# A change to a kernel

A Trainium2 kernel in raw Bass. Each change is traced through the code before it is run; then its result is given, and at the end why.

## The inputs

From the reference program:

~~~python
D_MODEL = 1024
BATCH = 1
SEQ = 512
DEPTH = 2
N_HEADS = 16
HEAD_DIM = 64
ATTN_WIDTH = N_HEADS * HEAD_DIM
DILATED_PATTERNS = ((128, 1), (512, 4), (2048, 16))
N_GROUPS = len(DILATED_PATTERNS)
FOX_Q_BLOCK = 128
ROT_DIM = HEAD_DIM // 4
ROPE_THETA = 500000.0
D_FF = -(-8 * D_MODEL // (3 * 256)) * 256
RMS_EPS = 1e-6
NEG_INF = -1e30
N_MIXERS = 2
N_A_LAYERS = (DEPTH + 1) // 2
N_B_LAYERS = DEPTH // 2
N_LRU = (DEPTH + 1) // 2
N_RET = DEPTH // 2
D_RNN = 3 * D_MODEL // 2
N_GATE_BLOCKS = 16
BLOCK_W = D_RNN // N_GATE_BLOCKS
CONV_W = 4
C_RG = 8.0
RET_HEADS = D_MODEL // 256
QK_HEAD = 256
V_HEAD = 2 * QK_HEAD
QK_DIM = RET_HEADS * QK_HEAD
V_DIM = RET_HEADS * V_HEAD
CHUNK = 128
ROPE_BASE = 10000.0
GN_EPS = 1e-5
_drawn_inputs = setup_inputs
def setup_inputs(seed=0):
    out = dict(first_inputs(seed))
    for name, value in second_inputs(seed + 1).items():
        if name != "x":
            out[name + "_2"] = value
    return out
def setup_inputs(seed=0):
    import zlib
    import numpy as np
    out = dict(_drawn_inputs(seed))
    spreads = {}
    factors = {'a_norm': 3.685, 'b_norm': 3.298, 'lru_b_a_2': 8.0, 'lru_b_x_2': 7.492}
    for name, (base, spread) in spreads.items():
        noise = np.random.default_rng([zlib.crc32(name.encode()), seed]).standard_normal(out[name].shape)
        drawn = base * np.exp(spread * noise) if base else spread * noise
        out[name] = __import__('jax').numpy.asarray(drawn.astype(out[name].dtype))
    for name, factor in factors.items():
        out[name] = (out[name] * factor).astype(out[name].dtype)
    return out
~~~

## The kernel

This version passes the check below. Parts that the changes do not touch are left out, as marked.

~~~python
from contextlib import ExitStack
import numpy as np
import concourse.bass as bass
from concourse import mybir
F32 = mybir.dt.float32
F32R = mybir.dt.float32r
ALU = mybir.AluOpType
ACT = mybir.ActivationFunctionType
AX = mybir.AxisListType
P = 128
T = 512
TB = T // P
D = 1024
DT = D // P
# ... lines 15 to 24 left out
PHASES = [("A", 72), ("AO", 8), ("F0", 44), ("D0", 22), ("BF", 1), ("B", 24), ("BO", 8), ("F1", 44),
          ("D1", 22), ("L", 24), ("LG", 8), ("LO", 12), ("R", 48), ("RO", 16)]
# ... lines 27 to 32 left out
VEC = {}
_n = 0
for _name, _count in [("a_norm", 8), ("ffn0", 8), ("b_norm", 8), ("ffn1", 8), ("final", 8), ("pre0", 8),
                      ("post0", 8), ("pre1", 8), ("conv0", LT), ("conv1", LT), ("conv2", LT), ("conv3", LT),
                      ("conv_b", LT), ("b_a", LT), ("b_x", LT), ("lam", LT), ("b_f", 1)]:
    VEC[_name] = _n
    _n += _count
NVEC = _n
# ... lines 41 to 45 left out
def program(nc, ws, x, vec, cst, sel, turn_a, turn_r, decay, post1, out):
    with ExitStack() as ctx:
        def sem(name):
            return ctx.enter_context(nc.semaphore(name))
# ... lines 50 to 57 left out
        R = sb("R", [P, DT, T])
        operand_at = top[0]
        XH = sb("XH", [P, DT, T], F32R)
        XL = sb("XL", [P, DT, T], F32R)
# ... lines 62 to 65 left out
        VC = sb("VC", [P, NVEC])
        GV = sb("GV", [P, 2, DT])
# ... lines 68 to 71 left out
        SQS = sb("SQS", [P, T])
# ... lines 73 to 93 left out
        A_O = a("A_O", [P, 4, 4, T])
# ... lines 95 to 113 left out
        XTOK = sb("XTOK", [P, TB, D], at=arena)
# ... lines 115 to 124 left out
        B_O = a("B_O", [P, DT, T])
# ... lines 126 to 155 left out
        L_O = sb("L_O", [P, DT, T], at=tmp)
# ... lines 157 to 171 left out
        R_ST = a("R_ST", [P, 64])
        base_qk = arena + 2 * 16 * T * 4
        OUT = sb("OUT", [P, TB, D], at=base_qk)
        GAIN = sb("GAIN", [P, D], at=base_qk + 16384)
        R_T = [sb("R_T1", [P, 2, T], at=base_qk + 16384), sb("R_T2", [P, 2, T], at=base_qk + 16384 + 4096)]
        PS = ctx.enter_context(nc.psum_tensor("PS", [P, 8, 512], F32))
        ident = CST[:, IDENT:IDENT + P]
        ones = CST[:, ONES:ONES + P]
        landed = [sem(f"landed{i}") for i in range(RING)]
# ... lines 181 to 189 stand in the diff
        sq_mul, sq_sum = sem("sq_mul"), sem("sq_sum")
        stat_done, rb_var, rb_std, rb_ready = sem("stat_done"), sem("rb_var"), sem("rb_std"), sem("rb_ready")
        tab_ready = sem("tab_ready")
        rot_a, rot_sh, rot_m, qk_ready, v_ready = (
            sem("rot_a"), sem("rot_sh"), sem("rot_m"), sem("qk_ready"), sem("v_ready"))
        s_done, max_done, nm_ready, p_ready = sem("s_done"), sem("max_done"), sem("nm_ready"), sem("p_ready")
        t_done, pt_copied, pv_done, o_copied = sem("t_done"), sem("pt_copied"), sem("pv_done"), sem("o_copied")
        st_turned, st_copied, st_step, st_exp, st_z = (
            sem("st_turned"), sem("st_copied"), sem("st_step"), sem("st_exp"), sem("st_z"))
        bc_done, bc_used, y_sum = sem("bc_done"), sem("bc_used"), sem("y_sum")
        g_ready, u_ready, sg_ready, gs_ready, ht_ready, hh_ready, hl_ready = (
            sem("g_ready"), sem("u_ready"), sem("sg_ready"), sem("gs_ready"), sem("ht_ready"), sem("hh_ready"),
            sem("hl_ready"))
        fz_done, lf_step, lf_exp, nc_ready, cb_done, cb_ready, dg_ready = (
            sem("fz_done"), sem("lf_step"), sem("lf_exp"), sem("nc_ready"), sem("cb_done"), sem("cb_ready"),
            sem("dg_ready"))
        bq_ready = sem("bq_ready")
        xr_ready, xc_ready, conv_step, ch_ready, cl_ready = (
            sem("xr_ready"), sem("xc_ready"), sem("conv_step"), sem("ch_ready"), sem("cl_ready"))
        lg_ready, lsg_ready, lgs_ready = sem("lg_ready"), sem("lsg_ready"), sem("lgs_ready")
        ls_step, ls_exp, ls_ready = sem("ls_step"), sem("ls_exp"), sem("ls_ready")
        sig_done, ae_done, q_done, sqrt_done, xs_done, ix_done, bt_done, h_done, y_done = (
            sem("sig_done"), sem("ae_done"), sem("q_done"), sem("sqrt_done"), sem("xs_done"), sem("ix_done"),
            sem("bt_done"), sem("h_done"), sem("y_done"))
        lo_copied, post_mul = sem("lo_copied"), sem("post_mul")
        rt_turned, rt_ready = sem("rt_turned"), sem("rt_ready")
        rr_step, rr_ready, rv_ready, rg_ready, rsg_ready, rgs_ready = (
            sem("rr_step"), sem("rr_ready"), sem("rv_ready"), sem("rg_ready"), sem("rsg_ready"), sem("rgs_ready"))
        rs_done, rpt_ready, ro_done, gn_step, gn_std, gn_ready, rn_ready, ry_ready, yt_done, yh_ready, yl_ready = (
            sem("rs_done"), sem("rpt_ready"), sem("ro_done"), sem("gn_step"), sem("gn_std"), sem("gn_ready"),
            sem("rn_ready"), sem("ry_ready"), sem("yt_done"), sem("yh_ready"), sem("yl_ready"))
        ss_done, fin_step, fin_std, o_scaled, o_ready, out_done = (
            sem("ss_done"), sem("fin_step"), sem("fin_std"), sem("o_scaled"), sem("o_ready"), sem("out_done"))
# ... lines 223 to 301 left out
        def stat(m, kind, h, blocks):
            half, g = A_BODIES[m]
            row = 4 * (3 * half + g)
            if isinstance(blocks, slice):
# ... lines 306 to 311 left out
        rr_bn, gn_r = sem("rr_bn"), sem("gn_r")
        e_done, st_hi, sel_ready = sem("e_done"), sem("st_hi"), sem("sel_ready")
        gv_ready, post_sq, fold_step = sem("gv_ready"), sem("post_sq"), sem("fold_step")
        front_done, front_used, v_half, r_part = sem("front_done"), sem("front_used"), sem("v_half"), sem("r_part")
        z_step = sem("z_step")
        spread_ready, ms_ready, mg_step, w_diff, w_exp, w_ready = (
            sem("spread_ready"), sem("ms_ready"), sem("mg_step"), sem("w_diff"), sem("w_exp"), sem("w_ready"))
# ... lines 319 to 331 left out
            if u < U["F0"]:
                hf, q = divmod(u - U["AO"], 4)
                return rows_of(U["AO"] + 4 * (q // 2) + 2 * hf, 256 * (q % 2))
            return [ws[u]]
        LANDED = []
        for u in range(UNITS):
            LANDED.append(16 * len(source(u)) + (LANDED[u - RING] if u >= RING else 0))
# ... lines 339 to 347 stand in the diff
                parts = source(u)
                for i, part in enumerate(parts):
                    slot = WR[:, u % RING, :]
                    if len(parts) == 2:
                        slot = slot[:, 512 * i:512 * i + 512].rearrange("p (k c) -> p k c", k=2)
                    sp.dma_start(slot, part).then_inc(landed[u % RING], 16)
            for tb in range(TB):
                sp.wait_ge(o_ready, 2 * tb + 2)
                sp.dma_start(out[tb * P:(tb + 1) * P, :], OUT[:, tb, :]).then_inc(out_done, 16)
            sp.wait_ge(out_done, 16 * TB)
        @block.tensor
        def _(pe):
            def unit(u, kpair, hi, lo, bank, first, last, stationary, ready=None):
                s = u % RING
                pe.wait_ge(lo_ready, u + 1)
                for kk in range(2):
# ... lines 364 to 366 left out
                    for o in range(4):
                        if stationary:
                            cols = slice(kk * T + o * P, kk * T + (o + 1) * P)
                            pairs = [(WH[:, s, cols], hi[:, k, :]), (WH[:, s, cols], lo[:, k, :]),
                                     (WL[:, s, cols], hi[:, k, :])]
                        else:
                            cols = slice(kk * T, (kk + 1) * T)
# ... lines 374 to 386 left out
            def statistics(s, bank, groups=()):
                pe.wait_ge(sq_sum, 7 * (s + 1) if s < 6 else 7 * s)
                mm = pe.matmul(PS[:, bank, :], ones, SQS[:, :], start=True, stop=True)
                for g in groups:
                    for b in range(TB):
                        mm = pe.matmul(PS[:, bank + 1, 4 * g + b:4 * g + b + 1], token_block(SQS[:, :], g, b),
                                       ones[:, 0:1], start=True, stop=True)
                mm.then_inc(stat_done, 1)
            def x_ready(v):
                def wait(k):
                    pe.wait_ge(x_hi, 8 * v + k + 1)
                    pe.wait_ge(x_lo, 8 * v + k + 1)
                return wait
            def attention(items, item0, own, values_ready, Q, K, V, PR, PT, forget):
                other = 4 - own
                N = len(items)
                for n in range(N + 3):
                    if n < N:
                        h, segs = items[n]
                        rows = slice(HD * (h % 2), HD * (h % 2) + HD)
# ... lines 407 to 427 left out
                    if 0 <= m < N:
                        h, segs = items[m]
                        rows = slice(HD * (h % 2), HD * (h % 2) + HD)
# ... lines 431 to 434 left out
                        if pair >= 2 and h % 2 == 0:
                            pe.wait_ge(o_copied, PAIR0[0] + pair - 1)
                        for qb, kbs, c in segs:
                            for j, kb in enumerate(kbs):
                                mm = pe.matmul(PS[rows, own + pair % 2, qb * P:(qb + 1) * P],
                                               V[:, kb, h * HD:(h + 1) * HD],
                                               PT[:, m % 2, c + j * P:c + (j + 1) * P],
# ... lines 442 to 454 stand in the diff
                pe.matmul(PS[:, bank + o, :], WH[:, s, cols], lo[:, k, :], start=False, stop=False)
                return pe.matmul(PS[:, bank + o, :], WL[:, s, cols], hi[:, k, :], start=False, stop=last)
            def pair_unit(u, k0, hi, lo, bank, first, last, ready=None):
                pe.wait_ge(lo_ready, u + 1)
                for kk in range(4):
                    if ready is not None:
                        ready(k0 + kk)
# ... lines 462 to 467 left out
            def value_unit(u, j, g, half, first, last):
                cols = WH[:, u % RING, :], WL[:, u % RING, :]
                for kk in range(2):
                    wh, wl = (c[:, kk * T:(kk + 1) * T] for c in cols)
                    for o in (2 * half, 2 * half + 1):
                        xh = token_block(XH[:, 2 * j + kk, :], g, o)
                        xl = token_block(XL[:, 2 * j + kk, :], g, o)
                        pe.matmul(PS[:, o, :], xh, wh, start=first and kk == 0, stop=False)
                        pe.matmul(PS[:, o, :], xh, wl, start=False, stop=False)
                        mm = pe.matmul(PS[:, o, :], xl, wh, start=False, stop=last and kk == 1)
                return mm
            def projected(m):
                u, g = U["A"] + 12 * m, A_BODIES[m][1]
                for n in range(4):
                    if n >= 2:
# ... lines 483 to 488 stand in the diff
                for j in range(4):
                    pe.wait_ge(lo_ready, u + 8 + j + 1)
                    if j == 0:
                        pe.wait_ge(rot_sh, 8 * m + 6)
                    mm = value_unit(u + 8 + j, j, g, 0, j == 0, j == 3)
                    if j == 3:
# ... lines 495 to 500 left out
            def attend(e):
# ... lines 502 to 504 left out
                if kind == "scores":
                    m, i, h, segs, _ = item_of(e)
                    rows = slice(HD * (h % 2), HD * (h % 2) + HD)
# ... lines 508 to 525 left out
                elif kind == "merge":
# ... lines 527 to 530 left out
                    rows, cols = slice(32 * g, 32 * g + 8), slice(t * P, (t + 1) * P)
# ... lines 532 to 541 left out
                if item_of(e - 3):
                    m, i, h, segs, n = item_of(e - 3)
                    rows = slice(HD * (h % 2), HD * (h % 2) + HD)
# ... lines 545 to 563 left out
            for q in range(4):
# ... lines 565 to 568 left out
                half_unit = pair_unit(U["AO"] + q, 0, XH, XL, FIRST_BANK[q % 2], True, True, x_ready(1))
# ... lines 570 to 575 left out
            for q in range(4):
                if q < 2:
                    pe.wait_ge(r_part, 6 + 2 * q)
                else:
                    pe.wait_ge(r_done, 8 + 2 * q - 2)
# ... lines 581 to 586 left out
            def swiglu(layer, v, s):
                f, dn = U[f"F{layer}"], U[f"D{layer}"]
                for j in range(11):
# ... lines 590 to 594 left out
                    group(f + 4 * j, 4, XH, XL, 4 if j % 2 == 0 else 0, ready=x_ready(v),
# ... lines 596 to 606 left out
            pe.wait_ge(r_done, 21)
            pe.wait_ge(lo_ready, u + 1)
            for k in range(DT):
                x_ready(3)(k)
                cols = slice(k * P, (k + 1) * P)
                pe.matmul(PS[:, 4, :], WH[:, u % RING, cols], XH[:, k, :], start=k == 0, stop=False)
                pe.matmul(PS[:, 4, :], WH[:, u % RING, cols], XL[:, k, :], start=False, stop=False)
                mm = pe.matmul(PS[:, 4, :], WL[:, u % RING, cols], XH[:, k, :], start=False, stop=k == DT - 1)
# ... lines 615 to 625 left out
            for half in range(2):
                u = U["B"] + 12 * half
                own, other = body_banks(half), 4 - body_banks(half)
                group(u, 4, XH, XL, own, between=None if half else {1: lambda: statistics(2, 6, (0,))})
# ... lines 630 to 634 left out
                group(u + 4, 4, XH, XL, other)
                pe.wait_ge(bq_ready, 8 * half + 4)
                group(u + 8, 4, XH, XL, own, stationary=False)
# ... lines 638 to 649 left out
            pe.wait_ge(sel_in, 16)
            for t in range(DT):
# ... lines 652 to 654 left out
            for d in range(2):
                if d:
                    pe.wait_ge(bc_used, 8)
                group(U["BO"] + 4 * d, 4, XH, XL, 4 * d, ready=x_ready(4))
            swiglu(1, 5, 3)
            def two_norms():
                pe.wait_ge(sq_sum, 42)
                pe.matmul(PS[:, 6, :], ones, SQS[:, :], start=True, stop=True).then_inc(stat_done, 1)
                pe.matmul(PS[:, 7, :], ones, L_X[:, 1, :], start=True, stop=True).then_inc(stat_done, 1)
            for j in range(3):
                if j:
                    pe.wait_ge(xr_ready, 4 * j)
                group(U["L"] + 8 * j, 4, XH, XL, 0, ready=x_ready(6),
# ... lines 668 to 671 left out
                group(U["L"] + 8 * j + 4, 4, XH, XL, 4)
            pe.wait_ge(xr_ready, 12)
            pe.wait_ge(lg_ready, 12)
            for j in range(4):
                pe.wait_ge(ch_ready, 3 * j + 3)
                pe.wait_ge(cl_ready, 3 * j + 3)
                for which in range(2):
# ... lines 679 to 683 left out
                    for o in range(3):
                        blocks = [(n, i) for n, (i, oo) in enumerate(GATE_BLOCKS) if oo == o]
                        for n, i in blocks:
                            cols = slice(n * P, (n + 1) * P)
# ... lines 688 to 697 left out
            def post_sums(a, b):
                pe.wait_ge(lo_copied, 1)
                for k in range(a, b):
                    pe.wait_ge(post_sq, k + 1)
                    mm = pe.matmul(PS[:, 0, :], ones, L_G[:, k, :], start=k == 0, stop=k == DT - 1)
# ... lines 703 to 714 left out
            for h in range(RH):
                u = U["R"] + 12 * h
                own, other = own_banks(h), 4 - own_banks(h)
                group(u, 4, XH, XL, own, ready=x_ready(7),
# ... lines 719 to 723 left out
                group(u + 4, 4, XH, XL, other, stationary=False)
                pe.wait_ge(rr_step, 4 * h + 4)
                group(u + 8, 4, XH, XL, own, stationary=False)
# ... lines 727 to 742 left out
            def residual_turned():
                pe.wait_ge(yl_ready, 16)
                pe.wait_ge(yh_ready, 16)
                for b in range(TB):
                    if b >= 2:
                        pe.wait_ge(rt_ready, b - 1)
                    for k in range(DT):
                        mm = pe.transpose(PS[:, 4 + 2 * (b % 2) + k // 4, (k % 4) * P:(k % 4 + 1) * P],
                                          R[:, k, b * P:(b + 1) * P], ident)
# ... lines 752 to 760 left out
        def _(act):
            halved = [0]
            def split(end):
                for u in range(halved[0], min(end, UNITS)):
                    s = u % RING
                    act.wait_ge(landed[s], LANDED[u])
                    nc.scalar.activation(WH[:, s, :], WR[:, s, :], ACT.Copy).then_inc(hi_ready, 1)
                halved[0] = max(halved[0], end)
            def build_x(v, version, gain, before, ks=range(DT)):
                for k in ks:
                    act.wait_ge(r_done, 8 * version + k + 1)
                    if k == ks[0]:
                        act.wait_ge(unit_used, before)
                    nc.scalar.activation(XH[:, k, :], R[:, k, :], ACT.Copy,
                                         scale=VC[:, VEC[gain] + k:VEC[gain] + k + 1]).then_inc(x_hi, 1)
# ... lines 776 to 784 stand in the diff
                    act.wait_ge(nm_ready, n + 1)
                    for qb, kbs, c in segs:
                        w = slice(c, c + P * len(kbs))
                        x = nc.scalar.activation(A_P[:, n % 3, w], A_P[:, n % 3, w], ACT.Exp, bias=stat(m, 0, h, qb),
                                                 accum_out=stat(m, 1, h, qb))
                    x.then_inc(p_ready, 1)
                elif ENTRIES[e][0] == "weights":
                    act.wait_ge(w_diff, 2 * ENTRIES[e][1] + 2)
                    nc.scalar.activation(A_W, A_W, ACT.Exp).then_inc(w_exp, 1)
                elif ENTRIES[e][0] == "turn":
                    act.wait_ge(front_done, FRONT[e] + 1)
                    nc.scalar.activation(A_WH[0:96, :], PS[0:96, S_BANK + FRONT[e] % 2, :], ACT.Copy).then_inc(st_hi, 1)
                elif ENTRIES[e][0] == "merge":
                    _, half, t, j = ENTRIES[e]
# ... lines 799 to 807 stand in the diff
                    split(u + i // 2 + 4)
                    if m == 0 and i == 7:
                        root(0, T + 12)
                    if m == 1 and i == 0:
                        for g in range(3):
                            rows = slice(32 * g, 32 * g + 8)
                            nc.scalar.activation(A_SR[rows, :].rearrange("p (h j) -> p h j", h=8),
                                                 CST[rows, IDENT + 32 * g:IDENT + 32 * g + 8].unsqueeze(2)
                                                 .to_broadcast([8, 8, HD]), ACT.Copy).then_inc(sel_ready, 1)
                    for e in SPOT.get((m, i), ()):
                        attend(e)
                    if i >= 22:
# ... lines 820 to 826 left out
                        for b in (2 * i - 44, 2 * i - 43):
                            nc.scalar.activation(A_V[:, b, :], PS[:, b, :], ACT.Copy, scale=rstd_col(A_BODIES[m][1], b))\
# ... lines 829 to 832 left out
            for k in range(4):
                nc.scalar.activation(XH[:, k, :], A_Y[:, k, :], ACT.Copy).then_inc(x_hi, 1)
# ... lines 835 to 840 left out
            for q in range(4):
                split(ao + 4 + q + 4)
                build_x(2, 1, "ffn0", ao + 4, (2 * q, 2 * q + 1))
            def swiglu(layer, s):
# ... lines 845 to 847 left out
                for j in range(11):
# ... lines 849 to 855 left out
                    nc.scalar.activation(HH[:, 2 * j:2 * j + 2, :], F_U[:, :, :], ACT.Copy).then_inc(hh_ready, 1)
# ... lines 857 to 859 left out
            build_x(3, 2, "b_norm", d0, range(0, 4))
            split(d0 + 26)
            build_x(3, 2, "b_norm", d0, range(4, 8))
            split(U["BF"] + 7)
            root(2, T + 4)
            act.dma_start(B_SEL[:, :], sel).then_inc(sel_in, 16)
            split(U["BF"] + 9)
            act.wait_ge(lf_step, 3)
            nc.scalar.activation(B_E[:, :], B_A[:, :], ACT.Exp, scale=-1.0).then_inc(lf_exp, 1)
            def gate_copied(half, h):
# ... lines 870 to 873 left out
                nc.scalar.activation(B_CB[:, hh % 2, :], PS[:, body_banks(half) + 2 + h % 2, :], ACT.Copy)\
                    .then_inc(cb_ready, 1)
            for half in range(2):
# ... lines 877 to 882 left out
                for b in range(TB):
                    nc.scalar.activation(B_V[:, b, :], PS[:, body_banks(half) + b, :], ACT.Copy, scale=rstd_col(0, b))\
                        .then_inc(v_ready, 1)
                item0 = ITEM0[6 + half]
                for n, (h, segs) in enumerate(FORGET_ITEMS):
# ... lines 888 to 891 left out
                    w = slice(0, P * len(kbs))
# ... lines 893 to 897 left out
            for t in range(DT):
                act.wait_ge(bc_used, t + 1)
                nc.scalar.activation(XH[:, t, :], B_Q[:, t % 2, :], ACT.Copy).then_inc(x_hi, 1)
            split(U["BO"] + 8)
            split(U["F1"] + 4)
            build_x(5, 3, "ffn1", U["F1"])
# ... lines 904 to 906 left out
            for k in range(DT):
                act.wait_ge(r_done, 32 + k + 1)
                if k == 0:
                    act.wait_ge(unit_used, U["F1"] + 44)
                nc.scalar.activation(XH[:, k, :], R[:, k, :], ACT.Copy, scale=GV[:, 1, k:k + 1]).then_inc(x_hi, 1)
# ... lines 912 to 916 left out
            nc.scalar.activation(L_S[:, 1, :], L_S[:, 0, :], ACT.Exp, scale=-1.0).then_inc(ls_exp, 1)
            for j in range(3):
# ... lines 919 to 921 left out
                for o in range(4):
# ... lines 923 to 926 left out
                    nc.scalar.activation(L_XC[:, c % 2, :], L_XR[:, c % 2, 3:T + 3], ACT.Identity,
                                         scale=VC[:, VEC["conv3"] + c:VEC["conv3"] + c + 1],
                                         bias=VC[:, VEC["conv_b"] + c:VEC["conv_b"] + c + 1]).then_inc(xc_ready, 1)
                    act.wait_ge(conv_step, 3 * c + 3)
                    nc.scalar.activation(CH[:, c, :], L_XC[:, c % 2, :], ACT.Copy).then_inc(ch_ready, 1)
# ... lines 932 to 939 left out
            for j in range(5):
                i = j % 2
                if j < 4:
# ... lines 943 to 948 left out
                    for which, (dst, bias) in enumerate(((L_R2[i], "b_a"), (L_I2[i], "b_x"))):
                        act.wait_ge(unit_used, u + which + 1)
                        for o in range(3):
                            c = VEC[bias] + 3 * j + o
                            nc.scalar.activation(dst[:, o, :], PS[:, 4 * which + o, :], ACT.Sigmoid,
                                                 bias=VC[:, c:c + 1]).then_inc(sig_done, 1)
# ... lines 955 to 958 left out
                if j < 4:
# ... lines 960 to 962 left out
                    for o in range(3):
                        c = 3 * j + o
                        nc.scalar.activation(L_A2[i][:, o, :], L_R2[i][:, o, :], ACT.Exp, scale=L_S[:, 5, c:c + 1])\
                            .then_inc(ae_done, 1)
                    act.wait_ge(ae_done, 6 * j + 3)
                    for o in range(3):
                        c = 3 * j + o
                        nc.scalar.activation(L_R2[i][:, o, :], L_R2[i][:, o, :], ACT.Tanh, scale=L_S[:, 7, c:c + 1])\
# ... lines 971 to 973 left out
                if j:
                    act.wait_ge(y_done, j)
                    for o in range(3):
                        nc.scalar.activation(CH[:, 3 * (j - 1) + o, :], L_A2[1 - i][:, o, :], ACT.Copy)\
                            .then_inc(ch_ready, 1)
            split(U["LO"] + 10)
            for d in range(2):
# ... lines 981 to 983 left out
                for k in range(4 * d, 4 * d + 4):
                    nc.scalar.activation(L_G[:, k, :], PS[:, k, :], ACT.Square).then_inc(post_sq, 1)
                split(U["LO"] + 16) if d == 0 else None
            root(6)
            build_x(7, 6, "pre1", U["R"])
            act.wait_ge(post_mul, 8)
            act.dma_start(R_COS[:, :], turn_r[0]).then_inc(rotr_in, 16)
            act.dma_start(R_SIN[:, :], turn_r[1]).then_inc(rotr_in, 16)
            def outputs_high(h):
                for j in range(4):
                    act.wait_ge(yt_done, 4 * h + j + 1)
                    nc.scalar.activation(YH[:, 4 * h + j, :], PS[:, own_banks(h) + j, :], ACT.Copy)\
                        .then_inc(yh_ready, 1)
            for h in range(RH):
                u = U["R"] + 12 * h
# ... lines 999 to 1001 left out
                else:
                    act.wait_ge(r_done, 56)
                act.dma_start(R_D[:, :], decay[h]).then_inc(decay_in, 16)
# ... lines 1005 to 1013 left out
                for b in range(TB):
                    nc.scalar.activation(R_G[:, b, :], PS[:, other + b, :], ACT.Copy, scale=rstd_col(0, b))\
# ... lines 1016 to 1018 left out
                    nc.scalar.activation(R_SG[:, b % 2, :], PS[:, other + b, :], ACT.Sigmoid,
                                         scale=rstd_col(0, b)).then_inc(rsg_ready, 1)
# ... lines 1021 to 1024 left out
                for b in range(TB):
                    nc.scalar.activation(R_V[:, b, :], PS[:, own + b, :], ACT.Copy, scale=rstd_col(0, b))\
# ... lines 1027 to 1032 left out
                for b in range(TB):
                    if 4 * h + b >= 2:
                        act.wait_ge(ry_ready, 4 * h + b - 1)
                    nc.scalar.activation(R_SG[:, b % 2, :], PS[:, own + b, :], ACT.Identity,
                                         scale=R_ST[:, 12 + b:13 + b], bias=R_ST[:, 16 + b:17 + b])\
# ... lines 1038 to 1041 left out
            act.dma_start(GAIN[:, :], post1.partition_broadcast(P)).then_inc(gain_in, 16)
            split(U["RO"] + 12)
            for d in range(2):
                act.wait_ge(unit_used, U["RO"] + 8 * (d + 1))
                for b in range(TB):
                    if 4 * d + b:
                        act.wait_ge(ss_done, 4 * d + b)
                    nc.scalar.activation(R_PT[:, 0:T], PS[:, 4 * d + b, :], ACT.Square,
# ... lines 1050 to 1054 left out
        def _(pool):
            def squares(s, src, ready, i=None):
                i = s if i is None else i
                for k in range(DT):
                    ready(k)
                    if k == 0:
                        if s:
                            pool.wait_ge(stat_done, s)
                        nc.gpsimd.tensor_tensor(SQS[:, :], src[:, 0, :], src[:, 0, :], ALU.mult).then_inc(sq_mul, 1)
                        continue
                    if 7 * i + k - 1:
                        pool.wait_ge(sq_sum, 7 * i + k - 1)
                    nc.gpsimd.tensor_tensor(SQT[:, :], src[:, k, :], src[:, k, :], ALU.mult).then_inc(sq_mul, 1)
                    pool.wait_ge(sq_mul, 8 * i + k + 1)
# ... lines 1069 to 1075 stand in the diff
                body = 3 * half + j
                pool.wait_ge(front_used, FRONT[e] + 1)
                if j == 1:
                    if half and t == 0:
                        pool.wait_ge(x_lo, 8 + 4)
                    nc.gpsimd.tensor_tensor(A_Y[:, t, :], A_O[:, (body - 1) % 4, t, :], A_O[:, body % 4, t, :], ALU.add)\
                        .then_inc(y_sum, 1)
                if j == 2:
                    pool.wait_ge(y_sum, 8 * half + 2 * t + 1)
                    nc.gpsimd.tensor_tensor(A_Y[:, t, :], A_Y[:, t, :], A_O[:, body % 4, t, :], ALU.add)\
                        .then_inc(y_sum, 1)
            def rotate(m, n):
# ... lines 1088 to 1093 left out
                nc.gpsimd.tensor_tensor(by_step(dst, g), steps_of(A_T1[:, r % 2, :], g), steps_of(A_SH[:, r % 2, :], g),
                                        ALU.add).then_inc(qk_ready, 1)
# ... lines 1096 to 1105 left out
            def swiglu(layer, s, version):
                squares(s, R, residual(version))
# ... lines 1108 to 1113 left out
            squares(2, R, residual(2))
# ... lines 1115 to 1117 left out
            for k in range(DT):
                pool.wait_ge(r_done, 32 + k + 1)
                first, n, m = SQS if k == 0 else SQT, 32 + 2 * k, 28 + 2 * k - 2
                second = L_X[:, 1, :] if k == 0 else L_X[:, 2, :]
                if k == 1:
                    pool.wait_ge(sq_mul, 34)
                if k >= 2:
                    pool.wait_ge(sq_sum, m)
                nc.gpsimd.tensor_tensor(first[:, :], R[:, k, :], R[:, k, :], ALU.mult).then_inc(sq_mul, 1)
                pool.wait_ge(sq_mul, n + 1)
                nc.gpsimd.tensor_tensor(second, first[:, :], GV[:, 0, k:k + 1].to_broadcast([P, T]), ALU.mult)\
                    .then_inc(sq_mul, 1)
                if k:
                    nc.gpsimd.tensor_tensor(SQS[:, :], SQS[:, :], SQT[:, :], ALU.add).then_inc(sq_sum, 1)
                    pool.wait_ge(sq_mul, n + 2)
                    nc.gpsimd.tensor_tensor(L_X[:, 1, :], L_X[:, 1, :], L_X[:, 2, :], ALU.add).then_inc(sq_sum, 1)
# ... lines 1134 to 1138 left out
            for j in range(4):
# ... lines 1140 to 1143 left out
                tiles, i = slice(3 * j, 3 * j + 3), j % 2
                nc.gpsimd.tensor_tensor(L_X[:, :, :], CH[:, tiles, :].bitcast(F32), CL[:, tiles, :].bitcast(F32),
                                        ALU.add).then_inc(xs_done, 1)
# ... lines 1147 to 1151 left out
            squares(7, R, residual(6), 6)
            for h in range(RH):
                for j in range(4):
# ... lines 1155 to 1158 left out
                    nc.gpsimd.tensor_tensor(R_QK[:, j, :], R_T[0][:, i, :], R_T[1][:, 1 - i, :],
                                            ALU.subtract if i == 0 else ALU.add).then_inc(rr_ready, 1)
        @block.vector
        def _(dve):
            tt, stt, ts = nc.vector.tensor_tensor, nc.vector.scalar_tensor_tensor, nc.vector.tensor_scalar
            lowered = [0]
            def split(end):
                for u in range(lowered[0], min(end, UNITS)):
                    s = u % RING
                    dve.wait_ge(hi_ready, u + 1)
                    tt(WL[:, s, :], WR[:, s, :], WH[:, s, :].bitcast(F32), ALU.subtract).then_inc(lo_ready, 1)
                lowered[0] = max(lowered[0], end)
            def x_low(v, gain, k):
                dve.wait_ge(x_hi, 8 * v + k + 1)
                dve.wait_ge(r_done, 8 * VERSION[v] + k + 1)
                stt(XL[:, k, :], R[:, k, :], VC[:, VEC[gain] + k:VEC[gain] + k + 1], XH[:, k, :].bitcast(F32),
                    ALU.mult, ALU.subtract).then_inc(x_lo, 1)
            VERSION = {0: 0, 2: 1, 3: 2, 5: 3, 6: 5, 7: 6}
            def r_inc(ins):
                ins.then_inc(r_done, 1)
            def variance(s, bank, width=T):
                dve.wait_ge(stat_done, s + 1)
                v = PS[:, bank:bank + 2, :].rearrange("p b t -> p (b t)")
                ts(RB[:, 0:width], v[:, 0:width], 1.0 / D, RMS_EPS, ALU.mult, ALU.add).then_inc(rb_var, 1)
# ... lines 1183 to 1186 left out
            def add_out(v, gain, end, unit_step, late=False):
                for d in range(2):
# ... lines 1189 to 1193 left out
                    for k in range(4 * d, 4 * d + 4):
                        r_inc(tt(R[:, k, :], R[:, k, :], PS[:, k, :], ALU.add))
                        if gain and k % 4 and not late:
                            x_low(v, gain, k - 1)
                    if gain and not late:
                        x_low(v, gain, 4 * d + 3)
                for k in range(DT if gain and late else 0):
                    x_low(v, gain, k)
            def attention_tail(items, n, item0, bank, PT, copy_out):
# ... lines 1203 to 1206 left out
                        dve.wait_ge(pv_done, item0 + m - 1)
                    w = width(items[m][1])
                    nc.vector.tensor_copy(PT[:, m % 2, 0:w], PS[:, bank + 2 + m % 2, 0:w]).then_inc(pt_copied, 1)
                m = n - 3
                if 0 <= m < len(items):
                    h = items[m][0]
# ... lines 1213 to 1229 stand in the diff
                    if g == 0:
                        return CST[:, BAND + P * (2 - len(kbs)):BAND + 2 * P]
                    return CST[:, BAND + P:BAND + 2 * P] if g == 1 else CST[:, CLASS:CLASS + P]
                return of
            def own_stats(half):
                row = 12 * half
# ... lines 1236 to 1238 left out
            def weigh(half):
# ... lines 1240 to 1248 left out
                tt(A_W[:, 0], A_M[:, :, :], nm0, ALU.subtract).then_inc(w_diff, 1)
                tt(A_W[:, 1:3], A_M[:, :, :].unsqueeze(1).to_broadcast([P, 2, TB, 8]), nm12, ALU.subtract)\
# ... lines 1251 to 1255 left out
                tt(A_M[:, :, :], A_DZ[:, 0, :, :], A_DZ[:, 1, :, :], ALU.add).then_inc(z_step, 1)
                dve.wait_ge(z_step, 4 * half + 3)
                tt(A_M[:, :, :], A_M[:, :, :], A_DZ[:, 2, :, :], ALU.add).then_inc(z_step, 1)
# ... lines 1259 to 1263 left out
            def y_low(t):
                dve.wait_ge(x_hi, 8 + 4 + t + 1)
                tt(A_YL[:, t, :], A_Y[:, t, :], A_YH[:, t, :].bitcast(F32), ALU.subtract).then_inc(x_lo, 1)
            def attend(e):
                kind, bank = ENTRIES[e][0], S_BANK + FRONT[e] % 2
                if kind == "scores":
# ... lines 1270 to 1272 left out
                    for qb, kbs, c in segs:
                        w = slice(c, c + P * len(kbs))
                        x = nc.vector.tensor_tensor_reduce(A_P[:, n % 3, w], PS[:, bank, w], mask(kbs), HD ** -0.5,
                                                           3 * MASKED, ALU.add, ALU.max, A_MX[:, n % 2, qb:qb + 1])
                    x.then_inc(front_used, 1)
                    dve.wait_ge(front_used, FRONT[e] + 1)
                    blocks = slice(segs[0][0], segs[-1][0] + 1)
# ... lines 1280 to 1294 left out
                elif kind == "turn":
                    dve.wait_ge(st_hi, ENTRIES[e][1] + 1)
                    tt(A_WL[0:96, :], PS[0:96, bank, :], A_WH[0:96, :].bitcast(F32), ALU.subtract)\
                        .then_inc(front_used, 1)
                elif kind == "merge":
# ... lines 1300 to 1302 left out
                    tt(A_O[:, slot, t, :], A_O[:, slot, t, :], PS[:, bank, :], ALU.mult).then_inc(front_used, 1)
# ... lines 1304 to 1312 left out
                if item_of(e - 3):
                    m, i, h, segs, n = item_of(e - 3)
                    if last_of_pair(m, i):
# ... lines 1316 to 1319 left out
                        nc.vector.tensor_copy(by_class(A_O[:, m % 4, h // 2, :], g), classes_of(PS[:, O_BANK, :], g))\
# ... lines 1321 to 1329 left out
            for m in range(6):
                u = U["A"] + 12 * m
                for i in range(24):
                    split(u + i // 2 + 4)
                    if m == 0 and i == 7:
                        variance(0, T_BANK, T + 12)
                        rstd(0, T + 12)
                        dve.wait_ge(rota_in, 32)
# ... lines 1338 to 1356 left out
            for k in range(4):
                dve.wait_ge(x_hi, 8 + k + 1)
                tt(XL[:, k, :], A_Y[:, k, :], XH[:, k, :].bitcast(F32), ALU.subtract).then_inc(x_lo, 1)
            for i in range(8):
# ... lines 1361 to 1363 left out
                if i % 2:
                    q = i // 2
                    dve.wait_ge(unit_used, ao + q + 1)
                    for d in range(2):
                        tt(R[:, 2 * q + d, :], R[:, 2 * q + d, :], PS[:, FIRST_BANK[q % 2] + d, :], ALU.add)\
# ... lines 1369 to 1372 left out
            for q in range(4):
# ... lines 1374 to 1376 left out
                for d in range(2):
                    r_inc(tt(R[:, 2 * q + d, :], R[:, 2 * q + d, :], PS[:, FIRST_BANK[q % 2] + d, :], ALU.add))
                if q:
                    x_low(2, "ffn0", 2 * q - 2)
                    x_low(2, "ffn0", 2 * q - 1)
            x_low(2, "ffn0", 6)
            x_low(2, "ffn0", 7)
            def swiglu(layer, s):
# ... lines 1385 to 1389 left out
                def low(j):
                    dve.wait_ge(hh_ready, 11 * layer + j + 1)
                    tt(HL[:, 2 * j:2 * j + 2, :], F_U[:, :, :], HH[:, 2 * j:2 * j + 2, :].bitcast(F32),
                       ALU.subtract).then_inc(hl_ready, 1)
# ... lines 1394 to 1424 left out
            step(ts(B_Z[:, :], B_Z[:, :], VC[0:NH, VEC["b_f"]:VEC["b_f"] + 1], None, ALU.add))
            step(stt(B_A[:, :], B_Z[:, :], -1.0, B_Z[:, :], ALU.mult, ALU.max))
            dve.wait_ge(lf_exp, 1)
            def log1p_half(e, s, w, q, stp):
                stp(ts(w, e, 2.0, None, ALU.add))
# ... lines 1430 to 1433 left out
                for odd in (15, 13, 11, 9, 7, 5, 3):
                    stp(stt(q, q, 1.0 / odd, w, ALU.add, ALU.mult))
                stp(stt(q, q, 1.0, s, ALU.add, ALU.mult))
            log1p_half(B_E[:, :], B_S[:, :], B_W[:, :], B_A[:, :], step)
            step(ts(B_Z[:, :], B_Z[:, :], 0.0, None, ALU.min))
            step(stt(B_A[:, :], B_A[:, :], 2.0, B_Z[:, :], ALU.mult, ALU.subtract))
            step(ts(B_A[:, :], B_A[:, :], 8.0, None, ALU.mult))
            step(nc.vector.memset(B_1[:, :], 1.0))
            nc.vector.tensor_tensor_scan(B_NC[:, :], B_1[:, :], B_A[:, :], 0.0, ALU.mult, ALU.add)\
                .then_inc(nc_ready, 1)
            def masked_gate(hh):
                dve.wait_ge(cb_ready, hh + 1)
                tt(B_DG[:, hh % 2, :].rearrange("p (b t) -> p b t", b=TB),
                   B_CB[:, hh % 2, :].rearrange("p (b t) -> p b t", b=TB),
                   CST[:, BAND + P:BAND + 2 * P].unsqueeze(1).to_broadcast([P, TB, P]), ALU.add).then_inc(dg_ready, 1)
            for half in range(2):
# ... lines 1450 to 1464 left out
                for n in range(len(FORGET_ITEMS) + 4):
                    if n < len(FORGET_ITEMS):
# ... lines 1467 to 1474 left out
                        diag = slice(qb * P, (qb + 1) * P)
                        ttr = nc.vector.tensor_tensor_reduce
                        if qb:
                            w = slice(0, qb * P)
                            ttr(B_P[:, n % 3, w], PS[:, other + n % 2, w], B_CB[:, hh % 2, w], HD ** -0.5, 3 * MASKED,
                                ALU.add, ALU.max, B_MX[:, hh, qb, 1:2])
                        ttr(B_P[:, n % 3, diag], PS[:, other + n % 2, diag], B_DG[:, hh % 2, diag], HD ** -0.5, 3 * MASKED,
                            ALU.add, ALU.max, B_MX[:, hh, qb, 0:1]).then_inc(max_done, 1)
# ... lines 1483 to 1496 left out
            for t in range(DT):
                dve.wait_ge(bc_done, t + 1)
                if t >= 2:
                    dve.wait_ge(x_lo, 8 * 4 + t - 1)
                tt(B_Q[:, t % 2, :], B_O[:, t, :], PS[:, 4 + t % 4, :], ALU.mult).then_inc(bc_used, 1)
                dve.wait_ge(x_hi, 8 * 4 + t + 1)
                tt(XL[:, t, :], B_Q[:, t % 2, :], XH[:, t, :].bitcast(F32), ALU.subtract).then_inc(x_lo, 1)
# ... lines 1504 to 1512 left out
            lam = VC[:, VEC["lam"]:VEC["lam"] + LT]
            nc.vector.memset(L_XR[:, :, 0:3], 0.0).then_inc(ls_ready, 1)
            dve.wait_ge(ls_ready, 1)
            for k in range(DT):
                dve.wait_ge(x_hi, 48 + k + 1)
                stt(XL[:, k, :], R[:, k, :], GV[:, 1, k:k + 1], XH[:, k, :].bitcast(F32), ALU.mult, ALU.subtract)\
                    .then_inc(x_lo, 1)
            lstep(stt(L_S[:, 0, :], lam, -1.0, lam, ALU.mult, ALU.max))
            split(U["L"] + 8)
            dve.wait_ge(stat_done, 6)
            ts(L_X[:, 0, :], PS[:, 6, :], 1.0 / D, RMS_EPS, ALU.mult, ALU.add).then_inc(rb_var, 1)
# ... lines 1524 to 1526 left out
            stt(RB[:, 0:T], L_X[:, 0, :], RMS_EPS, RB[:, 0:T], ALU.mult, ALU.add).then_inc(rb_var, 1)
            rstd(4)
            def after_first_inputs():
# ... lines 1530 to 1532 left out
                for k in range(DT):
                    c = VEC["final"] + k
                    r_inc(stt(R[:, k, :], R[:, k, :], VC[:, c:c + 1], L_X[:, 0, :], ALU.mult, ALU.mult))
                dve.wait_ge(ls_exp, 1)
                softplus()
            def softplus():
                log1p_half(L_S[:, 1, :], L_S[:, 2, :], L_S[:, 3, :], L_S[:, 4, :], lstep)
                lstep(ts(L_S[:, 2, :], lam, 0.0, None, ALU.min))
                lstep(stt(L_S[:, 3, :], L_S[:, 4, :], 2.0, L_S[:, 2, :], ALU.mult, ALU.subtract))
# ... lines 1542 to 1544 left out
            def convolve(c):
                for i in range(3):
# ... lines 1547 to 1550 left out
                    stt(L_XC[:, c % 2, :], L_XR[:, c % 2, i:i + T], VC[:, w:w + 1], L_XC[:, c % 2, :],
                        ALU.mult, ALU.add).then_inc(conv_step, 1)
            def conv_low(c):
                dve.wait_ge(ch_ready, c + 1)
                tt(CL[:, c, :], L_XC[:, c % 2, :], CH[:, c, :].bitcast(F32), ALU.subtract).then_inc(cl_ready, 1)
# ... lines 1556 to 1574 left out
            for j in range(5):
# ... lines 1576 to 1578 left out
                if j:
# ... lines 1580 to 1583 left out
                    for o in range(3):
                        nc.vector.tensor_tensor_scan(L_R2[1 - i][:, o, :], L_A2[1 - i][:, o, :], L_I2[1 - i][:, o, :],
                                                     0.0, ALU.mult, ALU.add).then_inc(h_done, 1)
# ... lines 1587 to 1596 left out
                if j < 4:
                    dve.wait_ge(ae_done, 6 * j + 6)
                    dve.wait_ge(e_done, j + 1)
                    stt(L_E2[i], L_E2[i], 1.0, L_R2[i], ALU.add, ALU.mult).then_inc(q_done, 1)
# ... lines 1601 to 1610 left out
            for k in range(DT):
                c = VEC["post0"] + k
                stt(L_O[:, k, :], L_O[:, k, :], VC[:, c:c + 1], RB[:, 0:T], ALU.mult, ALU.mult).then_inc(post_mul, 1)
# ... lines 1614 to 1621 left out
            dve.wait_ge(rotr_in, 32)
# ... lines 1623 to 1627 left out
            def outputs_low(h):
                for j in range(4):
                    dve.wait_ge(yt_done, 4 * h + j + 1)
                    dve.wait_ge(yh_ready, 4 * h + j + 1)
                    tt(YL[:, 4 * h + j, :], PS[:, own_banks(h) + j, :], YH[:, 4 * h + j, :].bitcast(F32),
                       ALU.subtract).then_inc(yl_ready, 1)
            for h in range(RH):
# ... lines 1635 to 1655 left out
                dve.wait_ge(decay_in, 16 * (h + 1))
# ... lines 1657 to 1670 left out
                ts(R_ST[:, 8:12], st[:, :, 1], GN_EPS, None, ALU.add).then_inc(gn_step, 1)
# ... lines 1672 to 1674 left out
                stt(R_ST[:, 16:20], st[:, :, 0], -1.0, R_ST[:, 12:16], ALU.mult, ALU.mult).then_inc(gn_ready, 1)
# ... lines 1676 to 1689 left out
            dve.wait_ge(gain_in, 16)
# ... lines 1691 to 1697 left out
            tt(R_ST[:, 8:12], R_ST[:, 0:4], R_ST[:, 4:8], ALU.add).then_inc(fin_step, 1)
            dve.wait_ge(fin_step, 1)
            ts(R_ST[:, 8:12], R_ST[:, 8:12], 1.0 / D, RMS_EPS, ALU.mult, ALU.add).then_inc(fin_step, 1)
# ... lines 1701 to 1704 left out
            for b in range(TB):
                for d in range(2):
                    w = slice(T * d, T * d + T)
                    stt(OUT[:, b, w], R[:, 4 * d + b, :], R_ST[:, 12 + b:13 + b], OUT[:, b, w],
                        ALU.mult, ALU.add).then_inc(o_ready, 1)
# ... lines 1710 to 1738 left out
def kernel(**inputs):
# ... lines 1740 to 1771 left out
    vec = np.zeros((P, NVEC), f32)
# ... lines 1773 to 1795 left out
~~~

## The check

Each version is built for the chip and then run in the instruction-level simulator with its race detector on. The run must end, and the outputs must be finite and agree with the reference within bounds. A version can fail by a data race, a semaphore race, a deadlock, NaN or inf, wrong values, a read of memory that it has not written, or a refusal by the build. The simulator fills memory that was never written with NaN and refuses most reads of bytes that still belong to an earlier tile.

## Change 1, to the kernel above

~~~diff
--- before.py
+++ after.py
@@ -181,9 +181,10 @@
         hi_ready = sem("hi_ready")
         lo_ready = sem("lo_ready")
         unit_used = sem("unit_used")
-        consts_in, x_in, rota_in, rotr_in, gain_in, decay_in, sel_in = (
-            sem("consts_in"), sem("x_in"), sem("rota_in"), sem("rotr_in"), sem("gain_in"), sem("decay_in"),
+        consts_in, vec_in, rota_in, rotr_in, gain_in, decay_in, sel_in = (
+            sem("consts_in"), sem("vec_in"), sem("rota_in"), sem("rotr_in"), sem("gain_in"), sem("decay_in"),
             sem("sel_in"))
+        x_half = [sem(f"x_half{i}") for i in range(2)]
         x_turned = sem("x_turned")
         r_done = sem("r_done")
         x_hi, x_lo = sem("x_hi"), sem("x_lo")
@@ -339,9 +340,11 @@
         block = ctx.enter_context(nc.Block())
         @block.sync
         def _(sp):
-            sp.dma_start(XTOK[:, :, :], x.rearrange("(b p) d -> p b d", p=P)).then_inc(x_in, 16)
             sp.dma_start(CST[:, :], cst).then_inc(consts_in, 16)
-            sp.dma_start(VC[:, :], vec).then_inc(consts_in, 16)
+            for i in range(2):
+                columns = slice(T * i, T * i + T)
+                sp.dma_start(XTOK[:, :, columns], x.rearrange("(b p) d -> p b d", p=P)[:, :, columns])\
+                    .then_inc(x_half[i], 16)
             for u in range(UNITS):
                 if u >= RING:
                     sp.wait_ge(unit_used, u - RING + 1)
@@ -442,13 +445,15 @@
                                                start=j == 0, stop=j == len(kbs) - 1)
                         mm.then_inc(pv_done, 1)
             PAIR0 = [0]
-            pe.wait_ge(x_in, 16)
-            pe.wait_ge(consts_in, 32)
+            pe.wait_ge(consts_in, 16)
             for k in range(DT):
+                if k % 4 == 0:
+                    pe.wait_ge(x_half[k // 4], 16)
                 for b in range(TB):
                     mm = pe.transpose(PS[:, k, b * P:(b + 1) * P], XTOK[:, b, k * P:(k + 1) * P], ident)
                 mm.then_inc(x_turned, 1)
-            pe.wait_ge(r_done, 8)
+            pe.wait_ge(r_done, 2)
+            pe.wait_ge(x_lo, 2)
             def weight_rows(s, kk, o, hi, lo, k, bank, first, last):
                 cols = slice(256 * kk + o * P, 256 * kk + (o + 1) * P)
                 pe.matmul(PS[:, bank + o, :], WH[:, s, cols], hi[:, k, :], start=first, stop=False)
@@ -483,6 +488,9 @@
                         pe.wait_ge(rot_sh, 8 * m + 2 * n - 2)
                     elif m:
                         pe.wait_ge(v_ready, 4 * m - 2 + 2 * n)
+                    else:
+                        pe.wait_ge(r_done, 2 * n + 2)
+                        pe.wait_ge(x_lo, 2 * n + 2)
                     for j in range(2):
                         yield from pair_unit(u + 2 * n + j, 4 * j, XH, XL, FIRST_BANK[n % 2], j == 0, j == 1,
                                              None if m or n else x_ready(0))
@@ -776,9 +784,10 @@
             def root(s, width=T):
                 act.wait_ge(rb_var, s + 1)
                 nc.scalar.activation(RB[:, 0:width], RB[:, 0:width], ACT.Sqrt).then_inc(rb_std, 1)
+            act.dma_start(VC[:, :], vec).then_inc(vec_in, 16)
             act.dma_start(A_COS[:, :], turn_a[0]).then_inc(rota_in, 16)
             act.dma_start(A_SIN[:, :], turn_a[1]).then_inc(rota_in, 16)
-            act.wait_ge(consts_in, 32)
+            act.wait_ge(vec_in, 16)
             def attend(e):
                 if item_of(e):
                     m, i, h, segs, n = item_of(e)
@@ -799,9 +808,17 @@
                     if half and j == 2:
                         act.wait_ge(y_sum, 8 + 2 * t + 2)
                         nc.scalar.activation(A_YH[:, t, :], A_Y[:, t, :], ACT.Copy).then_inc(x_hi, 1)
-            for u in range(4):
-                split(u + 1)
-                build_x(0, 0, "a_norm", 0, range(2 * u, 2 * u + 2))
+            for d in range(2):
+                for k in range(4 * d, 4 * d + 4):
+                    act.wait_ge(x_turned, k + 1)
+                    nc.scalar.activation(XH[:, k, :], PS[:, k, :], ACT.Copy,
+                                         scale=VC[:, VEC["a_norm"] + k:VEC["a_norm"] + k + 1]).then_inc(x_hi, 1)
+                    if k == 1:
+                        split(1)
+            split(3)
+            for k in range(DT):
+                act.wait_ge(r_done, k + 1)
+                nc.scalar.activation(A_O[:, k // 4, k % 4, :], R[:, k, :], ACT.Square).then_inc(sq_mul, 1)
             for m in range(6):
                 u = U["A"] + 12 * m
                 for i in range(24):
@@ -1069,7 +1086,12 @@
                     nc.gpsimd.tensor_tensor(SQS[:, :], SQS[:, :], SQT[:, :], ALU.add).then_inc(sq_sum, 1)
             def residual(version):
                 return lambda k: pool.wait_ge(r_done, 8 * version + k + 1)
-            squares(0, R, residual(0))
+            for k in range(1, DT):
+                pool.wait_ge(sq_mul, k + 1)
+                if k > 1:
+                    pool.wait_ge(sq_sum, k - 1)
+                so_far = A_O[:, 0, 0, :] if k == 1 else SQS[:, :]
+                nc.gpsimd.tensor_tensor(SQS[:, :], so_far, A_O[:, k // 4, k % 4, :], ALU.add).then_inc(sq_sum, 1)
             pool.wait_ge(tab_ready, 2)
             def merge(e):
                 _, half, t, j = ENTRIES[e]
@@ -1213,17 +1235,20 @@
                     if h % 2 and (m == len(items) - 1 or items[m + 1][0] != h):
                         dve.wait_ge(pv_done, item0 + m + 1)
                         copy_out(h // 2)
-            dve.wait_ge(consts_in, 32)
+            dve.wait_ge(vec_in, 16)
             final, pre0 = VC[:, VEC["final"]:VEC["final"] + DT], VC[:, VEC["pre0"]:VEC["pre0"] + DT]
             tt(GV[:, 0, :], final, final, ALU.mult).then_inc(gv_ready, 1)
             tt(GV[:, 1, :], final, pre0, ALU.mult).then_inc(gv_ready, 1)
-            for k in range(DT):
-                dve.wait_ge(x_turned, k + 1)
-                r_inc(nc.vector.tensor_copy(R[:, k, :], PS[:, k, :]))
-            for u in range(4):
-                split(u + 1)
-                x_low(0, "a_norm", 2 * u)
-                x_low(0, "a_norm", 2 * u + 1)
+            for d in range(2):
+                for k in range(4 * d, 4 * d + 4):
+                    dve.wait_ge(x_hi, k + 1)
+                    r_inc(nc.vector.tensor_copy(R[:, k, :], PS[:, k, :]))
+                    c = VEC["a_norm"] + k
+                    stt(XL[:, k, :], PS[:, k, :], VC[:, c:c + 1], XH[:, k, :].bitcast(F32), ALU.mult, ALU.subtract)\
+                        .then_inc(x_lo, 1)
+                    if k == 1:
+                        split(1)
+            split(2)
             swap = list(range(8, 16)) + list(range(8)) + list(range(16, 32))
             def masks(g):
                 def of(kbs):
~~~

### Trace

1. The diff, hunk by hunk.
- Hunk 1: `x_in` is removed; `vec_in` and `x_half[0..1]` are added.
- Hunk 2 (SP): `CST` loads first on `consts_in`; `XTOK` loads in two 512-column halves on `x_half[i]`; the `VC` load leaves SP.
- Hunk 3 (PE): `consts_in` 16; `x_half[k // 4]` at k = 0 and 4; `r_done` 8 becomes `r_done` 2 and `x_lo` 2.
- Hunk 4 (PE, `projected`): for m = 0, n = 0 and 1, waits `r_done` and `x_lo` at 2n+2.
- Hunk 5 (ACT): issues the `VC` load on `vec_in` and waits for 16.
- Hunk 6 (ACT): `XH` is built from `PS[:, k, :]` after `x_turned`; `split(1)`, `split(3)`; squares of `R` go to `A_O` on `sq_mul`.
- Hunk 7 (Pool): `squares(0, ...)` becomes seven adds of `A_O` into `SQS` on `sq_sum`.
- Hunk 8 (DVE): `vec_in` 16; per k, waits `x_hi`, copies `R`, builds `XL` from PSUM; `split(1)`, `split(2)`.

2. DMA semaphores. `consts_in`, `vec_in` and each `x_half[i]` carry one DMA, waited at the full 16. The Trainium skill, "DMA: Bandwidth & Descriptors", states that only the full 16 means all data landed, which these waits respect. k = 0..3 read columns 0..511 and k = 4..7 read columns 512..1023, matching the halves. The semaphore count rises by two.

3. Who orders `CST` for ACT and DVE, now that their `consts_in` waits are gone? PE waits `consts_in` 16 before the transposes. ACT waits `x_turned` 1, and DVE waits `x_hi` 1 behind it. The printed `CST` reads (the `A_SR` copy, `masks`, `masked_gate`) come after these waits, so the chain covers them. `GV` reads only `VC`, behind `vec_in`. Pool's first added add waits `sq_mul` 2, behind ACT's waits.

4. Do ACT and DVE collide on bank k? The Trainium skill, "PSUM — Partial Sum Buffer", states that two engines on one bank and quadrant collide, reads against reads included. ACT reads bank k once, after `x_turned` k+1, and increments `x_hi`. DVE waits `x_hi` k+1 before both its reads of bank k. For k = 0, 3 and 7 the values are 1, 4 and 8. ACT meanwhile moves to bank k+1, and PE's transposes to higher banks. Closed by `dve.wait_ge(x_hi, k + 1)`. The `stt` has one tensor input from PSUM, which is legal. `XL` equals `PS * gain - XH`, and `R` is a copy of `PS`, so the values are unchanged.

5. PE's first projection matmuls overwrite banks that hold the transposed x. Is each bank drained first? DVE's last reader of bank k is the `stt` with `x_lo` = k+1, and ACT's read precedes it through `x_hi`.
- n = 0 waits `x_lo` 2, freeing banks 0 and 1, and writes `FIRST_BANK[0]` onward. The definition of `FIRST_BANK` is left out; the uses `FIRST_BANK[q % 2] + d` with d in 0..1 show two banks per entry.
- The first write in n = 0 follows the waits `r_done` 2 and `x_lo` 2, then `lo_ready` 1 and `x_ready(0)(0)`. The new waits free banks 2n and 2n+1, which fits `FIRST_BANK` = (0, 2).
- For any other value, n = 0 with j = 1 passes `x_ready(0)` up to k = 7, that is `x_lo` 8. By n = 1 all eight banks have had their last `stt`.
- `r_done` 8 is no longer waited on directly by PE. The copy of bank k precedes the `stt` on DVE's queue, on a separate semaphore. For banks 0..3 the explicit `r_done` waits of 2 and 4 cover it.
- For banks 4..7, the first later PE write lies in lines left out, except `statistics(0, ...)`. That waits `sq_sum` 7, behind `sq_mul` 8, behind `act.wait_ge(r_done, 8)`, so it is ordered after all copies.

6. Deadlock on the splits? ACT runs k = 0, 1, `split(1)` (needs `landed[0]`, which SP issues without waits for u < RING), k = 2..7, then `split(3)` for units 1 and 2. DVE runs k = 0, 1, `split(1)` (needs `hi_ready` 1), k = 2..7, then `split(2)` (needs `hi_ready` 2). None of these needs a projection matmul. The old code already split four units before the loop, so three are loadable. In the loop, `split(u + i // 2 + 4)` at m = 0, i = 0 takes ACT from 3 to 4 and DVE from 2 to 4. ACT's squares need `r_done` up to 8, which DVE gives before `split(2)`. PE's n = 1 needs `lo_ready` 3 and 4, given by DVE's first loop split. No cycle forms.

7. Counts on `sq_mul` and `sq_sum`. The old `squares(0)` gave 8 and 7; the new code gives 8 from ACT and 7 from Pool, so later thresholds `8 * i + k + 1` and `7 * i + k - 1` stand. Can ACT's and Pool's increments mix? Pool's next `sq_mul` increment is in `squares(1)`, after its wait for `sq_mul` 8 at k = 7 and for `stat_done` 1. Every wait up to 8 is met by ACT alone, and the next increment follows a wait that saw 8. `x_hi`, `x_lo` and `r_done` each still total 8 for version 0.

8. Pool's chain. k = 1 waits `sq_mul` 2 and writes `SQS` = `A_O[0,0]` + `A_O[0,1]`. k = 2 waits `sq_mul` 3 and `sq_sum` 1. k = 4 reads `A_O[:, 1, 0, :]` after `sq_mul` 5 and `sq_sum` 3. k = 7 reads `A_O[:, 1, 3, :]` after 8 and 6. Each block is written by ACT under the name `A_O` before it is read, and indices stay within [4, 4].

9. Does `A_O` overlap `XTOK`? `XTOK` sits `at=arena` with 4 × 1024 × 4 = 16384 bytes; the offset of `A_O` is in lines left out. Suppose they overlap. The squares follow ACT's `x_turned` 8 wait, and that increment is on the last transpose. The Trainium skill, "TensorE: Matmul & The Clock Gate", states that matmuls end in program order, so every read of `XTOK` is done. No read of `XTOK` follows. The `A_COS` and `A_SIN` loads keep their place.

10. The next writer of `A_O` slot 0 is DVE's `tensor_copy` of attention outputs for m = 0. Is it ordered after Pool's reads? DVE at m = 0, i = 7 runs `variance(0, ...)`, waiting `stat_done` 1, behind `sq_sum` 7. Attention outputs need the rotated and scaled operands, which come after `rstd(0)`. The copy therefore follows Pool's last add.

11. Weighing. No printed line shows a race, a count mismatch, a cycle or an unwritten read. The riskiest new access is PE's first write into `FIRST_BANK[0]` while DVE still drains higher banks. It is closed by `pe.wait_ge(r_done, 2 * n + 2)` and `pe.wait_ge(x_lo, 2 * n + 2)`, which fit banks 0..3, though the constant itself is left out. The next risk is reuse of banks 4..7 without a direct `r_done` 8 wait. The forecast is a pass.

Verdict before the run: it passes the check (chance of passing: 72 in 100).

### Result

The version passed the check. It also gave the right result on a Trainium2 chip.

## Why change 1 passed

A near version failed with a data race:

~~~text
PsumBankConflict: PSUM bank conflict (core 0): Activation READ(PS) and the earlier DVE READ(PS) both use PSUM bank 0, partitions 0-31, and nothing orders them: the earlier instruction is DVE instruction #3 and engine Activation is only synchronized with DVE instructions through #0.
Prior Instruction I-15416 : DVE TensorCopy wait:S[x_turned]>=1 out=[dt.float32@R_49_set:[[4096, 128], [1, 512]]] in=[dt.float32@PS_set:[[4096, 128], [1, 512]]]  update:S[r_done]++1
[cut]
~~~

From that version to this one:

~~~diff
--- before.py
+++ after.py
@@ -814,5 +814,6 @@
                     nc.scalar.activation(XH[:, k, :], PS[:, k, :], ACT.Copy,
                                          scale=VC[:, VEC["a_norm"] + k:VEC["a_norm"] + k + 1]).then_inc(x_hi, 1)
-                split(d + 1)
+                    if k == 1:
+                        split(1)
             split(3)
             for k in range(DT):
@@ -1241,11 +1242,12 @@
             for d in range(2):
                 for k in range(4 * d, 4 * d + 4):
-                    dve.wait_ge(x_turned, k + 1)
+                    dve.wait_ge(x_hi, k + 1)
                     r_inc(nc.vector.tensor_copy(R[:, k, :], PS[:, k, :]))
-                    dve.wait_ge(x_hi, k + 1)
                     c = VEC["a_norm"] + k
                     stt(XL[:, k, :], PS[:, k, :], VC[:, c:c + 1], XH[:, k, :].bitcast(F32), ALU.mult, ALU.subtract)\
                         .then_inc(x_lo, 1)
-                split(d + 1)
+                    if k == 1:
+                        split(1)
+            split(2)
             swap = list(range(8, 16)) + list(range(8)) + list(range(16, 32))
             def masks(g):
~~~

The change lets two engines read the transposed x straight from PSUM: ACT builds `XH[:, k, :]` from `PS[:, k, :]`, and DVE copies `R[:, k, :]` and builds `XL[:, k, :]` from the same bank. The deciding rule is in the Trainium skill, "PSUM — Partial Sum Buffer": two engines on one bank and quadrant at once collide, read against read included, and colliding readers mostly get wrong data. The message agrees with it.

The line that keeps this right is `dve.wait_ge(x_hi, k + 1)`, placed ahead of both DVE reads. ACT's single read of bank k increments `x_hi` to k + 1, so DVE enters the bank only after ACT has left it.

In the near version the copy stood behind `dve.wait_ge(x_turned, k + 1)` alone, and the `x_hi` wait came after it, guarding only the `stt`. The message names that copy: I-15416, a DVE TensorCopy with `wait:S[x_turned]>=1`, reading PS and updating `r_done`, that is k = 0, bank 0. The other party, "Activation READ(PS)", is likely the `XH[:, 0, :]` copy, which also waits only for `x_turned` 1. Both reads stand in the passing version; only the order of the wait protects them. In the original kernel ACT built `XH` from `R`, so DVE was the only reader of those banks.

The trace in hindsight. Step 4 decided it: it named the read-against-read collision and closed it with `dve.wait_ge(x_hi, k + 1)`. Step 2's "The semaphore count rises by two" holds: three added, one removed. Step 5 rested on a guess, `FIRST_BANK` = (0, 2), and on left-out PE writes to banks 4..7. Its argument "For any other value" covers only n = 1: the first writes of n = 0 come before the wait for `x_lo` 8, so `FIRST_BANK[0]` = 0 stayed an assumption. Step 9 did not need the left-out offset of `A_O`, since it argued the case of overlap; step 10 rested on left-out waits that tie the attention copy to `rstd(0)`. The pass settles these doubts for the simulator's race detector, and the chip run separately gave the right result.

To carry over. When a change makes ScalarE and VectorE both read the same PSUM bank and quadrant, check that the second engine is ordered after the first reader's read, as `dve.wait_ge(x_hi, k + 1)` does here, before every read of its own; a shared wait on the producer's semaphore does not order the two readers.
